# A change to a kernel

A Trainium2 kernel in Tile for eight cores. Each change is traced through the code before it is run; then its result is given, and at the end why.

## The inputs

From the reference program:

~~~python
D_MODEL = 1024
BATCH = 1
SEQ = 1024
DEPTH = 2
GRID_W = 64
CTX_LEN = 256
N_MIXERS = 2
POS_BASE = 10000.0
EPS = 1e-6
CONV_WIDTH = 31
CONV_PAD = CONV_WIDTH // 2
GLA_HEADS = 4
GLA_KEY_DIM = D_MODEL // 2
GLA_VAL_DIM = D_MODEL
GLA_HEAD_K = GLA_KEY_DIM // GLA_HEADS
GLA_HEAD_V = GLA_VAL_DIM // GLA_HEADS
GLA_GATE_RANK = 16
GLA_GATE_NORM = 16.0
GLA_CHUNK = 64
GLA_IN_DIM = 2 * GLA_KEY_DIM + 2 * GLA_VAL_DIM + 2 * GLA_GATE_RANK
MOE_GROUPS = 4
MOE_PER_GROUP = 8
MOE_EXPERTS = MOE_GROUPS * MOE_PER_GROUP
MOE_TOP_K = 2
MOE_FF = D_MODEL // 2
MOE_BLOCK = 128
N_CONV_LAYERS = (DEPTH + 1) // 2
N_GLA_LAYERS = DEPTH // 2
kernel_name = 'hybrid_conv_gla_hmoe_prefix_dit'
_drawn_inputs = setup_float32
def setup_float32(seed: int = 0) -> dict:
    key = jax.random.key(0)
    ks = iter(jax.random.split(key, 32))
    nrm = lambda shape, scale: jax.random.normal(next(ks), shape, jnp.float32) * scale
    d, l, lc, lg = D_MODEL, DEPTH, N_CONV_LAYERS, N_GLA_LAYERS
    e, f = MOE_EXPERTS, MOE_FF
    return {
        'x': nrm((BATCH, SEQ, d), 1.0),
        'c': nrm((BATCH, d), 1.0),
        'ctx': nrm((BATCH, CTX_LEN, d), 1.0),
        'c_ctx': nrm((d,), 1.0),
        'ada_w': nrm((l, d, 6 * d), 0.5 * d ** -0.5),
        'ada_b': nrm((l, 6 * d), 0.01),
        'norm_g': 1.0 + nrm((l, 2, d), 0.01),
        'final_g': 1.0 + nrm((d,), 0.01),
        'conv_pw1_w': nrm((lc, d, 2 * d), d ** -0.5),
        'conv_pw1_b': nrm((lc, 2 * d), 0.01),
        'conv_dw_w': nrm((lc, CONV_WIDTH, d), CONV_WIDTH ** -0.5),
        'conv_dw_b': nrm((lc, d), 0.01),
        'conv_ln_g': 1.0 + nrm((lc, d), 0.01),
        'conv_ln_b': nrm((lc, d), 0.01),
        'conv_pw2_w': nrm((lc, d, d), d ** -0.5),
        'conv_pw2_b': nrm((lc, d), 0.01),
        'gla_w_in': nrm((lg, d, GLA_IN_DIM), d ** -0.5),
        'gla_gk_up': nrm((lg, 2, GLA_GATE_RANK, GLA_KEY_DIM), GLA_GATE_RANK ** -0.5),
        'gla_gk_b': nrm((lg, 2, GLA_KEY_DIM), 0.1),
        'gla_head_g': 1.0 + nrm((lg, GLA_VAL_DIM), 0.01),
        'gla_w_o': nrm((lg, GLA_VAL_DIM, d), GLA_VAL_DIM ** -0.5),
        'moe_wg': nrm((l, d, MOE_GROUPS), d ** -0.5),
        'moe_bg': nrm((l, MOE_GROUPS), 0.01),
        'moe_wr': nrm((l, d, e), d ** -0.5),
        'moe_br': nrm((l, e), 0.01),
        'moe_w1': nrm((l, e, d, f), d ** -0.5),
        'moe_w3': nrm((l, e, d, f), d ** -0.5),
        'moe_w2': nrm((l, e, f, d), f ** -0.5),
    }
def setup_float32(seed=0):
    import zlib
    import numpy as np
    out = dict(_drawn_inputs(seed))
    spreads = {}
    factors = {'ctx': 4.592,
     'c_ctx': 6.733,
     'ada_b': 3.537,
     'norm_g': 5.117,
     'final_g': 5.743,
     'conv_pw1_b': 8.0,
     'conv_dw_b': 8.0,
     'conv_ln_g': 8.0,
     'conv_ln_b': 8.0,
     'conv_pw2_b': 8.0,
     'gla_gk_b': 5.562,
     'gla_head_g': 8.0,
     'moe_bg': 6.245,
     'moe_br': 7.661}
    for name, (base, spread) in spreads.items():
        noise = np.random.default_rng([zlib.crc32(name.encode()), seed]).standard_normal(out[name].shape)
        drawn = base * np.exp(spread * noise) if base else spread * noise
        out[name] = __import__('jax').numpy.asarray(drawn.astype(out[name].dtype))
    for name, factor in factors.items():
        out[name] = (out[name] * factor).astype(out[name].dtype)
    return out
def setup_inputs():
    return {k: jnp.asarray(v).astype(jnp.bfloat16) for k, v in setup_float32(0).items()}
~~~

## The kernel

This version passes the check below. Parts that the changes do not touch are left out, as marked.

~~~python
import numpy as np, math
from contextlib import ExitStack
import ml_dtypes
import concourse.bass as bass
from concourse import mybir
from concourse.kernels.custom_comms import mesh
AF = mybir.ActivationFunctionType
OP = mybir.AluOpType
F32 = mybir.dt.float32
BF = mybir.dt.bfloat16
FH = mybir.dt.float16
F32R = mybir.dt.float32r
U32 = mybir.dt.uint32
I32 = mybir.dt.int32
U16 = mybir.dt.uint16
AXL = mybir.AxisListType
# ... lines 17 to 22 stand in the diff
def input_shard_spec():
    return {"ada_w": (None, None, AX), "ada_b": (None, AX)}
def _tables():
    bf = ml_dtypes.bfloat16
    p = np.arange(128)
    ident = np.eye(128)
# ... lines 29 to 33 left out
    tb = np.concatenate([ident, upper, hilo], 1).astype(bf)
    s, t = p[:, None], p[None, :]
    gl = []
    for d in range(2):
        cum = ((s <= t) if d == 0 else (s >= t)).astype(float)
        ref = ((s <= 64) if d == 0 else (s >= 63)).astype(float)
        gl.append(np.stack([cum - ref, cum, 1.0 - cum, cum], 1))
    gl = np.stack(gl, 0).astype(bf)
    q = 256
    om = 1.0 / (10000.0 ** (np.arange(q, dtype=np.float32) / q)).astype(np.float32)
    r = np.arange(16, dtype=np.float32)[None, :] * om[:, None]
    c = np.arange(64, dtype=np.float32)[None, :] * om[:, None]
# ... lines 46 to 62 left out
def kernel(tc, ins, outs):
    nc = tc.nc
    V, S, G, T = nc.vector, nc.scalar, nc.gpsimd, nc.tensor
    es = ExitStack()
    with es, tc.manual_schedule(engines={ENG.SP, ENG.Activation}):
        _body(tc, nc, V, S, G, T, ins, outs, es)
def _body(tc, nc, V, S, G, T, ins, outs, es):
    pool = lambda n, bufs=1, st=es, **kw: st.enter_context(tc.sbuf_pool(name=n, bufs=bufs, **kw))
    cst = pool("cst")
    psA = es.enter_context(tc.psum_pool(name="psA", bufs=8))
# ... lines 73 to 78 stand in the diff
    def pa(name, cols=512):
        return psA.tile([128, cols], F32, tag="a", name=name)
    def pt(name, dt=None):
        return psA.tile([128, 1024], dt or BF, tag="a", name=name)
    def bl(ap, n):
        return ap.unsqueeze(2).to_broadcast([ap.shape[0], ap.shape[1], n])
    def bm(ap, k):
        return ap.unsqueeze(1).to_broadcast([ap.shape[0], k, ap.shape[1]])
# ... lines 87 to 90 left out
    es0 = ExitStack()
    es1 = ExitStack()
# ... lines 93 to 96 left out
    rd = nc.sync.dma_start
    tb = cst.tile([128, tb_np.shape[1]], BF, name="tb")
    nc.scalar.dma_start(out=tb[:], in_=tb_d[:, :])
    xo = c1.tile([128, 2, 1024], BF, name="xo")
    rd(out=xo[:, 0], in_=ins["x"][0, bass.ds(pid * 128, 128)])
    crow = c1.tile([16, 128], BF, name="crow")
    rd(out=crow[0:8, :], in_=ins["c"][0].rearrange("(k p) -> k p", p=128))
    rd(out=crow[8:16, :], in_=ins["c_ctx"][:].rearrange("(k p) -> k p", p=128))
    wad = [c1.tile([128, 8, 768], BF, name="wad0", tag="wad"), None]
    for k in range(4):
        rd(out=wad[0][:, 2 * k:2 * k + 2], in_=ins["ada_w"][0, 256 * k:256 * k + 256].rearrange("(k p) f -> p k f", p=128))
    rowa = c1.tile([60, 128], BF, name="rowa")
    nc.scalar.dma_start(out=rowa[16:28, :], in_=ins["ada_b"].rearrange("l (j p) -> (l j) p", p=128))
    nc.scalar.dma_start(out=rowa[28:60, :], in_=ins["norm_g"].rearrange("a b (k p) -> (a b k) p", p=128))
    nc.scalar.dma_start(out=rowa[0:16, :], in_=ins["conv_pw1_b"][0].rearrange("(k p) -> k p", p=128))
    tf = cst.tile([128, tf_np.shape[1]], F32, name="tf")
    nc.scalar.dma_start(out=tf[:], in_=tf_d[:, :])
    rd(out=xo[0:32, 1], in_=ins["ctx"][0, bass.ds(pid * 32, 32)])
    prown = c1.tile([128, 4, 2], F32, name="prown")
    rd(out=prown[:], in_=pro_d[bass.ds(pid, 1)].rearrange("o p k r -> (o p) k r"))
    ident, upper, hilo = tb[:, 0:128], tb[:, 128:256], tb[:, 256:276].rearrange("p (j c) -> p j c", c=2)
    pcol, eps = tf[:, 22:23], tf[:, 23:24]
    posc = tf[:, 32:288].rearrange("p (k c) -> p k c", k=4)
    idh = cst.tile([128, 128], FH, name="idh")
    V.tensor_copy(out=idh[:], in_=ident)
    W1 = c1.tile([128, 8, 2048], BF, name="W1")
    def load_w1(c, after=()):
        for h in range(2):
            o = 1024 * (1 - h) + 256 * c
            d = rd(out=W1[:, :, o:o + 256], in_=ins["conv_pw1_w"][0, :, o:o + 256].rearrange("(k p) f -> p k f", p=128))
# ... lines 127 to 131 left out
    def late_tables():
        for l in range(2):
            rd(out=wr[:, l, :, 0:4], in_=ins["moe_wg"][l].rearrange("(k p) f -> p k f", p=128))
            rd(out=wr[:, l, :, 4:36], in_=ins["moe_wr"][l].rearrange("(k p) f -> p k f", p=128))
            rd(out=wrb[:, l, 0:4], in_=ins["moe_bg"][l].partition_broadcast(128))
            rd(out=wrb[:, l, 4:36], in_=ins["moe_br"][l].partition_broadcast(128))
        rd(out=iota[:], in_=io_d[:, :])
        rd(out=shm_t[:], in_=sh_d[:, :])
        G.tensor_copy(out=wrf[:], in_=wr[:])
# ... lines 141 to 143 left out
    W13 = wmoe.tile([128, 4, 8, 1024], BF, name="W13")
    W2e = wmoe.tile([128, 4, 4, 1024], BF, name="W2e")
    def load_experts(l, es_, after=(), part=(0, 6)):
# ... lines 147 to 153 left out
    onesM = cst.tile([128, 128], BF, name="onesM")
    V.memset(onesM[:], 1.0 / 1024)
# ... lines 156 to 159 left out
    zrow = cst.tile([128, 256], FH, name="zrow")
    V.memset(zrow[:], 0.0)
# ... lines 162 to 165 left out
    def rstd(st, out, src, n, scale=1.0, bias=eps):
        t_ = st.tile([128, 160], F32, name="rs", tag="rstmp")
        S.activation(out=t_[:, 0:n], in_=src, func=AF.Ln, scale=scale, bias=bias)
        S.activation(out=out, in_=t_[:, 0:n], func=AF.Exp, scale=-0.5)
    def colmean(src, n, name):
        pm = pa(name)
        for k in range(8):
            T.matmul(pm[:, 0:n], lhsT=onesM[:], rhs=src[:, k, 0:n], start=(k == 0), stop=(k == 7))
        return pm
    nq = res.tile([128, 8, 160], BF, name="nq")
    nr = res.tile([128, 160], F32, name="nr")
    def norm_acc(n, wA=None):
        pn = pa("pnorm")
        pl = [pa("plog") for (a, b, v) in SEG if b <= n] if wA is not None else []
        def step(dt, cnt=1):
            S.activation(out=nq[:, dt:dt + cnt, 0:n], in_=xT_own[:, dt:dt + cnt, 0:n], func=AF.Square)
            for k in range(dt, dt + cnt):
                T.matmul(pn[:, 0:n], lhsT=onesM[:], rhs=nq[:, k, 0:n], start=(k == 0), stop=(k == 7))
                for p_, (a, b, v) in zip(pl, SEG):
                    T.matmul(p_[0:b - a, 0:36], lhsT=xT_own[:, k, a:b], rhs=wA[:, v, k], start=(k == 0), stop=(k == 7))
        return step, pn, pl
    def route_w(l, A, m, vs):
# ... lines 188 to 190 left out
        for v in range(vs):
            V.tensor_tensor(out=wA[:, v], in0=wrf[:, l], in1=bl(A[:, v], 36), op=OP.mult)
            V.tensor_tensor(out=wB[:], in0=wrf[:, l], in1=bl(m[:, v, 24:32], 36), op=OP.mult)
            pc = pa("pcr")
# ... lines 195 to 198 left out
    def norm_mod(pn, n, A, m, shofs, out, tmp, rdy=False, outc=None):
        if not rdy:
            rstd(res, nr[:, 0:n], pn[:, 0:n], n)
        r_ = nr
        V.tensor_tensor(out=tmp[:, :, 0:n], in0=xT_own[:, :, 0:n], in1=bm(r_[:, 0:n], 8), op=OP.mult)
        if n > 128:
            V.tensor_tensor(out=tmp[:, :, 128:n], in0=tmp[:, :, 128:n], in1=bl(A[:, 1], n - 128), op=OP.mult)
            V.tensor_tensor(out=outc if outc is not None else out[:, :, 128:n], in0=tmp[:, :, 128:n], in1=bl(m[:, 1, shofs:shofs + 8], n - 128), op=OP.add)
        for k in range(8):
            if k in (2, 5, 7):
                S.activation(out=out[:, k, 0:128], in_=tmp[:, k, 0:128], func=AF.Identity, scale=A[:, 0, k:k + 1], bias=m[:, 0, shofs + k:shofs + k + 1])
            else:
                V.tensor_scalar(out=out[:, k, 0:128], in0=tmp[:, k, 0:128], scalar1=A[:, 0, k:k + 1], scalar2=m[:, 0, shofs + k:shofs + k + 1], op0=OP.mult, op1=OP.add)
        return out
# ... lines 213 to 223 stand in the diff
    V.tensor_copy(out=pv[:, 0:60], in_=tp[:, 0:60])
    tp = pt("tpc")
    T.transpose(tp[:, 0:16], crow[:], ident[0:16, 0:16])
    ce = c1.tile([128, 16], F32, name="ce")
    S.activation(out=ce[:], in_=tp[:, 0:16], func=AF.Exp, scale=-1.0)
    V.tensor_scalar(out=ce[:], in0=ce[:], scalar1=1.0, scalar2=None, op0=OP.add)
    cs = c1.tile([128, 16], F32, name="cs")
    V.reciprocal(out=ce[:], in_=ce[:])
    V.tensor_tensor(out=cs[:], in0=tp[:, 0:16], in1=ce[:], op=OP.mult)
    s4 = res.tile([128, 8, 4], BF, name="s4")
    csv = cs[:].rearrange("p (v k) -> p k v", v=2)
    V.tensor_copy(out=s4[:, :, 0:2], in_=csv)
    V.tensor_tensor(out=s4[:, :, 2:4], in0=csv, in1=s4[:, :, 0:2], op=OP.subtract)
    xT_own = res.tile([128, 8, 160], F32, name="xTown")
    tp = pt("tpo")
    tpv = tp[:].rearrange("p (k t) -> p k t", k=8)
    for k in range(8):
        T.transpose(tpv[:, k], xo[:, 0, 128 * k:128 * k + 128], ident)
    for r in range(2):
        V.tensor_tensor(out=xT_own[:, 0:4, 64 * r:64 * r + 64], in0=tpv[:, 0:4, 64 * r:64 * r + 64], in1=bl(prown[:, :, r], 64), op=OP.add)
        V.tensor_tensor(out=xT_own[:, 4:8, 64 * r:64 * r + 64], in0=tpv[:, 4:8, 64 * r:64 * r + 64], in1=posc, op=OP.add)
    tp = pt("tpoc")
    tpv = tp[:].rearrange("p (k t) -> p k t", k=8)
    for k in range(8):
        T.transpose(tpv[:, k, 0:32], xo[0:32, 1, 128 * k:128 * k + 128], ident[0:32, 0:32])
    V.tensor_copy(out=xT_own[:, :, 128:160], in_=tpv[:, :, 0:32])
    def late_rows():
        tp = pt("tprows")
        T.transpose(tp[:, 0:66], rows[:], ident[0:66, 0:66])
        V.tensor_copy(out=pv[:, 60:126], in_=tp[:, 0:66])
    normg = pv[:, 28:60].rearrange("p (i k) -> p i k", k=8)
    finalg, lng, lnb, pw2b = pv[:, 60:68], pv[:, 68:76], pv[:, 76:84], pv[:, 84:92]
    mod = [None, None]
    def modulation(l):
        pm = pa(f"pmod{l}")
        pmv = pm[:, 0:24].rearrange("p (j c) -> p j c", c=4)
# ... lines 260 to 263 left out
        V.tensor_tensor(out=mt[:], in0=pmv[:, :, 2:4], in1=bl(pv[:, 16 + 6 * l:22 + 6 * l], 2), op=OP.add)
        mo = res.tile([128, 6, 2], F32, name=f"mo{l}")
        V.tensor_tensor(out=mo[:], in0=pmv[:, :, 0:2], in1=mt[:], op=OP.add)
        ma = res.tile([128, 8, 12], F32, name=f"ma{l}")
        mesh.tile_mesh_allgather_device(tc, ma[:], mo[:].rearrange("p j v -> p (j v)"), "R p f -> S p R f", replica_groups=RG)
# ... lines 269 to 273 left out
        for h in range(2):
# ... lines 275 to 277 left out
            av.append(a)
        return m, av, last
    acc = norm_acc(160)
# ... lines 281 to 288 left out
        rd(out=wad[1][:, 2 * k:2 * k + 2], in_=ins["ada_w"][1, 256 * k:256 * k + 256].rearrange("(k p) f -> p k f", p=128))
    rows = c1.tile([66, 128], BF, name="rows")
    rd(out=rows[0:8, :], in_=ins["final_g"][:].rearrange("(k p) -> k p", p=128))
    rd(out=rows[8:16, :], in_=ins["conv_ln_g"][0].rearrange("(k p) -> k p", p=128))
    rd(out=rows[16:24, :], in_=ins["conv_ln_b"][0].rearrange("(k p) -> k p", p=128))
    rd(out=rows[24:32, :], in_=ins["conv_pw2_b"][0].rearrange("(k p) -> k p", p=128))
    rd(out=rows[32:34, :], in_=ins["conv_dw_b"][0:1, bass.ds(pid * 128, 128)].to_broadcast([2, 128]))
    rd(out=rows[34:65, :], in_=ins["conv_dw_w"][0, :, bass.ds(pid * 128, 128)])
    rd(out=rows[65:66, :], in_=ins["conv_dw_b"][0:1, bass.ds(pid * 128, 128)])
# ... lines 298 to 305 left out
        S.copy(out=hh[:, 0, qs], in_=h1[:, qs])
        V.tensor_tensor(out=hh[:, 1, qs], in0=h1[:, qs], in1=hh[:, 0, qs], op=OP.subtract)
    bgh = c1.tile([128, 8], F32, name="bgh")
    V.tensor_scalar(out=bgh[:], in0=pv[:, 8:16], scalar1=0.5, scalar2=None, op0=OP.mult)
    us = c0.tile([128, 8, 2, 160], BF, name="us")
    glu = pool("glu", bufs=2, st=es0)
    for c in range(8):
# ... lines 313 to 318 left out
        S.activation(out=tg[:], in_=pg[:, 0:160], func=AF.Tanh, scale=0.5, bias=bgh[:, c:c + 1])
        ta = glu.tile([128, 160], F32, name="ta")
        V.tensor_scalar(out=ta[:], in0=pg[:, 160:320], scalar1=pv[:, c:c + 1], scalar2=None, op0=OP.add)
        tu = glu.tile([128, 160], F32, name="tu")
        V.scalar_tensor_tensor(out=tu[:], in0=tg[:], scalar=1.0, in1=ta[:], op0=OP.add, op1=OP.mult)
        S.copy(out=us[:, c, 0], in_=tu[:])
        V.tensor_tensor(out=us[:, c, 1], in0=tu[:], in1=us[:, c, 0], op=OP.subtract)
    ur = c0.tile([128, 8, 2, 160], BF, name="ur")
    mesh.tile_mesh_alltoall_device(tc, ur[:].rearrange("p s c t -> p s (c t)"), us[:].rearrange("p s c t -> p s (c t)"), replica_groups=RG)
    mod1, A1, _ = modulation(1)
# ... lines 329 to 331 left out
    V.tensor_scalar(out=dwp[:], in0=pv[:, 94:125], scalar1=0.5, scalar2=None, op0=OP.mult)
    dg = c0.tile([128, NPE, 128], BF, name="dg")
    for k in range(NPE):
        (V if k % 2 else G).tensor_scalar(out=dg[:, k], in0=ident, scalar1=dwp[:, k:k + 1], scalar2=None, op0=OP.mult)
    es0.close()
    c1 = pool("conv2", st=es1, reuse_waits="tile")
    big = pool("big", bufs=6, st=es1, reuse_waits="tile")
# ... lines 339 to 343 left out
    for i in range(2):
        (V.tensor_copy if i else S.copy)(out=U[:, i, 15:1039].rearrange("p (s t) -> p s t", s=8), in_=ur[:, :, i, 0:128])
        got = V.tensor_copy(out=U[:, i, 1069:1325].rearrange("p (s t) -> p s t", s=8), in_=ur[:, :, i, 128:160])
    for k in range(4):
        d = rd(out=W2s[:, 2 * k:2 * k + 2], in_=ins["conv_pw2_w"][0, 256 * k:256 * k + 256].rearrange("(k p) f -> p k f", p=128))
# ... lines 349 to 354 left out
    V.tensor_tensor(out=u32[:], in0=U[:, 0], in1=U[:, 1], op=OP.add)
    pd = [pa("pd0"), pa("pd1"), pa("pd2")]
    for k in range(NPE):
        for i in range(2):
            for ci, (o, w) in enumerate(((0, 512), (512, 512), (1054, 256))):
# ... lines 360 to 362 left out
    for k in range(k0, 31):
        pr = aP if k == k0 else bg()
        S.activation(out=pr[:, 0:1310], in_=u32[:, k:k + 1310], func=AF.Identity, scale=dwp[:, k:k + 1])
        if k > k0:
            G.tensor_tensor(out=aP[:, 0:1310], in0=aP[:, 0:1310], in1=pr[:, 0:1310], op=OP.add)
# ... lines 368 to 372 left out
            V.scalar_tensor_tensor(out=aD[:, 0:1310], in0=u32[:, k:k + 1310], scalar=dwp[:, k:k + 1], in1=aD[:, 0:1310], op0=OP.mult, op1=OP.add)
    V.tensor_tensor(out=aD[:, 0:1310], in0=aD[:, 0:1310], in1=aP[:, 0:1310], op=OP.add)
    va = bg()[:, 0:1280].rearrange("p (s t) -> p s t", s=8)
    for ci in range(2):
        V.tensor_tensor(out=va[:, 4 * ci:4 * ci + 4, 0:128], in0=pd[ci][:].rearrange("p (s t) -> p s t", s=4), in1=aD[:, 512 * ci:512 * ci + 512].rearrange("p (s t) -> p s t", s=4), op=OP.add)
# ... lines 378 to 383 stand in the diff
        got = (S.copy if q else V.tensor_copy)(out=vq[:, qs], in_=vb[:, qs])
    load_experts(0, (2,), [got])
    zero_out(0)
    load_experts(0, (3,))
    pm = colmean(vq, 160, "pmean")
# ... lines 389 to 391 left out
    for q in range(2):
        qs = slice(4 * q, 4 * q + 4)
        V.tensor_tensor(out=vc[:, qs], in0=vb[:, qs], in1=bm(pm[:, 0:160], 4), op=OP.subtract)
        S.activation(out=vq[:, qs], in_=vc[:, qs], func=AF.Square)
    pm = colmean(vq, 160, "pvar")
    rs = c1.tile([128, 160], F32, name="rs")
    rstd(c1, rs[:], pm[:, 0:160], 160)
# ... lines 399 to 402 left out
    for q in range(2):
        qs = slice(4 * q, 4 * q + 4)
        V.tensor_tensor(out=z[:, qs], in0=vc[:, qs], in1=bm(rs[:], 4), op=OP.mult)
        for k in range(4 * q, 4 * q + 4):
            V.tensor_scalar(out=z[:, k], in0=z[:, k], scalar1=lng[:, k:k + 1], scalar2=lnb[:, k:k + 1], op0=OP.mult, op1=OP.add)
        S.activation(out=ez[:, qs], in_=z[:, qs], func=AF.Tanh, scale=0.5)
        V.scalar_tensor_tensor(out=z[:, qs], in0=ez[:, qs], scalar=1.0, in1=z[:, qs], op0=OP.add, op1=OP.mult)
        S.copy(out=yy[:, 0, qs], in_=z[:, qs])
        V.tensor_tensor(out=yy[:, 1, qs], in0=z[:, qs], in1=yy[:, 0, qs], op=OP.subtract)
# ... lines 412 to 414 left out
    G.tensor_scalar(out=gh[:], in0=mod0[:, :, 16:24], scalar1=0.5, scalar2=None, op0=OP.mult)
    for (a, b, v) in SEG:
        G.tensor_tensor(out=gb[:, v], in0=mod0[:, v, 16:24], in1=pw2b, op=OP.mult)
        G.tensor_tensor(out=xT_own[:, :, a:b], in0=xT_own[:, :, a:b], in1=bl(gb[:, v], b - a), op=OP.add)
    def resid(ps, dt, m, gofs, n):
        for (a, b, v) in SEG:
            if b <= n:
                V.scalar_tensor_tensor(out=xT_own[:, dt, a:b], in0=ps[:, a:b], scalar=m[:, v, gofs + dt:gofs + dt + 1], in1=xT_own[:, dt, a:b], op0=OP.mult, op1=OP.add)
    acc = norm_acc(160, wA0)
    for dt in range(8):
        pm = pa("pw2")
        for i in range(2):
            for k in range(8):
                T.matmul(pm[:, 0:160], lhsT=W2s[:, k, 128 * dt:128 * dt + 128], rhs=yy[:, i, k], start=(i + k == 0), stop=(i == 1 and k == 7))
        if dt > 1:
            acc[0](dt - 2)
# ... lines 431 to 436 stand in the diff
        nt = 10 if hasc else 8
        nb = NBLK[l]
        with ExitStack() as st_:
# ... lines 440 to 445 stand in the diff
            tanhexp()
            pr = pa("prt")
            for (a, b, v) in segs:
                T.matmul(pr[0:b - a, v:v + 1], lhsT=nr[0:1, a:b], rhs=onesf[0:1, 0:1], start=True, stop=True)
            rt = st.tile([128, 2], F32, name="rt")
# ... lines 451 to 453 left out
            for (a, b, v) in segs:
# ... lines 455 to 457 left out
            V.tensor_reduce(out=gm[:], in_=L[:, :, 0:4], axis=AXL.X, op=OP.max)
            ge = st.tile([128, 2, 4], F32, name="ge")
            V.tensor_tensor(out=ge[:], in0=L[:, :, 0:4], in1=bl(gm[:], 4), op=OP.subtract)
# ... lines 461 to 464 left out
            V.tensor_reduce(out=gs[:], in_=ge[:], axis=AXL.X, op=OP.add)
            Lm = st.tile([128, 2, 32], F32, name="Lm")
            for v in range(2):
                V.tensor_tensor(out=Lm[:, v].rearrange("p (g e) -> p g e", g=4), in0=L[:, v, 4:36].rearrange("p (g e) -> p g e", g=4), in1=bl(pen[:, v], 8), op=OP.add)
            mx = st.tile([128, 2, 8], F32, name="mx")
            mi = st.tile([128, 2, 8], U32, name="mi")
            for v in range(2):
                V.max_with_indices(mx[:, v], mi[:, v], Lm[:, v])
            ms = st.tile([128, 2, 32], F32, name="ms")
            V.tensor_tensor(out=ms[:], in0=Lm[:], in1=bl(mx[:, :, 1], 32), op=OP.is_ge)
            ex = st.tile([128, 2, 32], F32, name="ex")
            V.tensor_tensor(out=ex[:], in0=Lm[:], in1=bl(mx[:, :, 0], 32), op=OP.subtract)
# ... lines 477 to 480 left out
            V.tensor_reduce(out=den[:], in_=ex[:], axis=AXL.X, op=OP.add)
# ... lines 482 to 485 left out
            for (a, b, v) in segs:
# ... lines 487 to 491 left out
            mesh.tile_mesh_alltoall_device(tc, Gr[:].rearrange("p s v c g -> p s (v c g)"), G2[:].rearrange("p s v c g -> p s (v c g)"), replica_groups=RG)
            tmp = st.tile([128, 8, 160], F32, name="tmpm")
            hb = st.tile([128, 8, 160], FH, name="hb")
            norm_mod(pn, n, A, m, 24, hb, tmp, True)
            Hd = drp.tile([128 * nt, 1024], FH, name=f"Hd{l}")
            hrow = st.tile([128, 2, 1024], FH, name="hrow")
            for (a, b, v) in segs:
                tp = pt("tph", FH)
                for k in range(8):
                    T.transpose(tp[0:b - a, 128 * k:128 * k + 128], hb[:, k, a:b], idh[:])
                S.copy(out=hrow[0:b - a, v], in_=tp[0:b - a, :])
# ... lines 503 to 514 stand in the diff
                pg = pa("psh")
                for q in range(2):
                    for r in range(4):
                        T.matmul(pg[:, 8 * q:8 * q + 8], lhsT=shm[0:32, r], rhs=Gr[0:32, 4 * q + r, 1].rearrange("p c e -> p (c e)"), start=(r == 0), stop=(r == 3))
                V.tensor_copy(out=Ga[:, 8:10].rearrange("p j c e -> p (j c e)"), in_=pg[:, 0:16])
            M = st.tile([128, 10, 4], BF, name="M")
            V.tensor_scalar(out=M[:, 0:nt], in0=Ga[:, 0:nt, 0], scalar1=0.0, scalar2=None, op0=OP.is_gt)
            Vt = st.tile([128, 10, 5], BF, name="Vt")
            V.tensor_copy(out=Vt[:, 0:nt, 0:2], in_=hilo[:, 0:nt])
            V.memset(Vt[:, 0:nt, 4], 1.0)
            with nc.allow_low_precision("one nonzero term per sum"):
                V.tensor_reduce(out=Vt[:, 0:nt, 2:4], in_=Ga[:, 0:nt], axis=AXL.X, op=OP.add)
            pp = pa("ppos")
            ppv = pp[:, 0:4 * nt].rearrange("p (j e) -> p j e", e=4)
            Mv = M[:, 0:nt].rearrange("p j e -> p (j e)")
            T.matmul(pp[:, 0:4 * nt], lhsT=upper, rhs=Mv, start=True, stop=False)
            for s in range(1, nt):
                T.matmul(pp[:, 4 * s:4 * nt], lhsT=ones[:], rhs=Mv[:, 0:4 * (nt - s)], start=False, stop=(s == nt - 1))
            pc = pa("pcnt")
            for j in range(nt):
                T.matmul(pc[:, 0:4], lhsT=ones[:], rhs=M[:, j], start=(j == 0), stop=(j == nt - 1))
            cnt = st.tile([128, 4], F32, name="cnt")
            V.tensor_copy(out=cnt[:], in_=pc[:, 0:4])
            nxc = st.tile([128, 4, 9], F32, name="nxc")
            V.tensor_tensor(out=nxc[:], in0=bl(cnt[:], 9), in1=bm(tf[:, 4:13], 4), op=OP.is_gt)
            nx = st.tile([128, 4], F32, name="nx")
            V.tensor_reduce(out=nx[:], in_=nxc[:], axis=AXL.X, op=OP.add)
# ... lines 542 to 548 left out
            gtv = gt[:, 0:nt]
            V.tensor_scalar(out=gtv, in0=ppv, scalar1=128.0, scalar2=None, op0=OP.is_ge)
            V.tensor_tensor(out=gtv, in0=gtv, in1=bm(de[:], nt), op=OP.mult)
            V.tensor_tensor(out=gtv, in0=gtv, in1=ppv, op=OP.add)
            V.tensor_tensor(out=gtv, in0=gtv, in1=bm(tf[:, 0:4], nt), op=OP.add)
            V.tensor_tensor(out=gtv, in0=gtv, in1=M[:, 0:nt], op=OP.mult)
# ... lines 555 to 560 stand in the diff
            V.tensor_reduce(out=ef[:, 0:9], in_=ecmp[:], axis=AXL.X, op=OP.add)
            V.tensor_scalar(out=ef[:, 0:9], in0=ef[:, 0:9], scalar1=3.0, scalar2=None, op0=OP.min)
            V.tensor_scalar(out=ef[:, 9:10], in0=xi[:, 4:5], scalar1=4.0, scalar2=None, op0=OP.add)
            eidx = st.tile([128, 10], I32, name="eidx")
            V.tensor_copy(out=eidx[:], in_=ef[:])
            Yd = Yds[l]
            def slots(g0, nk, name):
                oh = bk1.tile([128, nt, 128 * nk], BF, name="oh" + name, tag="oh")
                if g0 == 0:
                    src = gsl
                else:
                    src = bk1.tile([128, 10], F32, name="gsx")
                    V.tensor_scalar(out=src[:, 0:nt], in0=gsl[:, 0:nt], scalar1=float(-g0), scalar2=None, op0=OP.add)
                for j in range(nt):
                    V.tensor_scalar(out=oh[:, j], in0=iota[:, 0:128 * nk], scalar1=src[:, j:j + 1], scalar2=None, op0=OP.is_equal)
                pi = pa("pidx")
                piv = pi[:, 0:5 * nk].rearrange("p (b c) -> p b c", c=5)
                for b in range(nk):
                    for j in range(nt):
                        T.matmul(piv[:, b], lhsT=oh[:, j, 128 * b:128 * b + 128], rhs=Vt[:, j], start=(j == 0), stop=(j == nt - 1))
                c_ = bk1.tile([128, nk, 5], F32, name="c_" + name, tag="c_")
                V.tensor_copy(out=c_[:], in_=piv)
                i_ = bk1.tile([128, 2, nk], F32, name="i_" + name, tag="i_")
                V.scalar_tensor_tensor(out=i_[:, 0], in0=c_[:, :, 0], scalar=128.0, in1=c_[:, :, 1], op0=OP.mult, op1=OP.add)
                iu = bk1.tile([128, 2, nk], U32, name="iu" + name, tag="iu" + name)
                V.tensor_copy(out=iu[:, 0], in_=i_[:, 0])
                V.tensor_scalar(out=c_[:, :, 4], in0=c_[:, :, 4], scalar1=-4096.0, scalar2=4096.0, op0=OP.mult, op1=OP.add)
                V.tensor_tensor(out=i_[:, 1], in0=i_[:, 0], in1=c_[:, :, 4], op=OP.add)
                V.tensor_copy(out=iu[:, 1], in_=i_[:, 1])
                w_ = bk1.tile([128, nk], F32, name="w_" + name, tag="w_" + name)
                V.tensor_tensor(out=w_[:], in0=c_[:, :, 2], in1=c_[:, :, 3], op=OP.add)
                return iu, w_
            def gather(iu, b):
                xg = bk.tile([128, 1024], FH, name="xg")
                G.indirect_dma_start(out=xg[:], out_offset=None, in_=Hd[:], in_offset=bass.IndirectOffsetOnAxis(ap=iu[:, 0, b:b + 1], axis=0))
                return xg
            def wsl(W, e, k, o, w=512):
                return W[:, e, k, o:o + w] if isinstance(e, int) else W[:, bass.ds(e, 1), k, o:o + w].rearrange("p o f -> p (o f)")
            def up(xg, e):
                xgT = bk.tile([128, 8, 128], FH, name="xgT")
                tp = pt("tpg", FH)
                for k in range(8):
                    T.transpose(tp[:, 128 * k:128 * k + 128], xg[:, 128 * k:128 * k + 128], idh[:])
                V.tensor_copy(out=xgT[:].rearrange("p k t -> p (k t)"), in_=tp[:])
                p1, p3 = pa("p1"), pa("p3")
                dyn = not isinstance(e, int)
                e1 = bk.tile([128, 512], F32, name="e1")
                for p_, o in ((p1, 0), (p3, 512)):
                    if dyn:
                        for k in range(8):
                            T.matmul(p_[:], lhsT=xgT[:, k], rhs=wsl(W13, e, k, o), start=(k == 0), stop=(k == 7))
                    else:
                        for f in range(4):
                            for k in range(8):
                                T.matmul(p_[:, 128 * f:128 * f + 128], lhsT=wsl(W13, e, k, o + 128 * f, 128), rhs=xgT[:, k], start=(k == 0), stop=(k == 7))
# ... lines 616 to 649 stand in the diff
                for f in loads[2 * b:2 * b + 2 if b + 1 < nb else None]:
                    f(last)
                if b + 2 < nb:
# ... lines 653 to 690 stand in the diff
    hd_ = pid // 2
    dr_ = pid % 2
    win = ins["gla_w_in"][0]
    Wkv = gw.tile([128, 8, 384], BF, name="Wkv")
    Wq = gw.tile([128, 8, 128], BF, name="Wq")
# ... lines 696 to 701 left out
    def ld(out, in_):
        def go(after):
            gate(rd(out=out, in_=in_), after)
        return go
    loads = [ld(gmb[:], gl_d[bass.ds(dr_, 1)].rearrange("o s m t -> s (o m) t"))]
    for t_, off, wd, o in ((Wkv, 512, 128, 0), (Wkv, 1024, 256, 128), (Wq, 0, 128, 0)):
        loads.append(ld(t_[:, :, o:o + wd], win[:, bass.ds(hd_ * wd + off, wd)].rearrange("(k p) f -> p k f", p=128)))
    loads.append(ld(lrw[:], win[:, bass.ds(dr_ * 16 + 3072, 16)].rearrange("(k p) f -> p k f", p=128)))
    loads.append(ld(gku[:], ins["gla_gk_up"][0, bass.ds(dr_, 1), :, bass.ds(hd_ * 128, 128)].rearrange("o r f -> (o r) f")))
    loads.append(ld(gkb[:], ins["gla_gk_b"][0, bass.ds(dr_, 1), bass.ds(hd_ * 128, 128)]))
    for k in range(4):
        loads.append(ld(Wg[:, 2 * k:2 * k + 2], win[256 * k:256 * k + 256, 2048:3072].rearrange("(k p) f -> p k f", p=128)))
    loads.append(ld(hgr[:], ins["gla_head_g"][0].partition_broadcast(128)))
    gmt = gw.tile([128, 3, 128], F32R, name="gmt")
    onesr = gw.tile([128, 2], F32R, name="onesr")
    acc = moe(0, 160, A0[1], mod0, acc, cr0, lambda: norm_acc(160), loads)
    with gst:
        g0 = pool("gla0", st=gst)
        sst = ExitStack()
        g1 = pool("gla", st=sst)
        hb = g0.tile([128, 8, 128], FH, name="hbg")
        sg = g0.tile([128, 1024], F32, name="sg")
        ob = g0.tile([128, 8, 256], F32, name="ob")
        hA = g1.tile([128, 8, 8, 128], FH, name="hA")
        hC = g1.tile([128, 8, 256], FH, name="hC")
        Wgk = g1.tile([128, 8, 128], FH, name="Wgk")
        with ExitStack() as nst:
            gn = pool("glan", st=nst)
            tmp = gn.tile([128, 8, 160], F32, name="tmpn")
            hbc = gn.tile([128, 8, 32], FH, name="hbc")
            hCr = gn.tile([128, 8, 8, 32], FH, name="hCr")
            norm_mod(acc[1], 160, A1[0], mod1, 0, hb, tmp, outc=hbc[:])
            mesh.tile_mesh_allgather_device(tc, hCr[:].rearrange("p r k t -> p r (k t)"), hbc[:].rearrange("p k t -> p (k t)"), "R p f -> S p R f", replica_groups=RG)
            mesh.tile_mesh_allgather_device(tc, hA[:].rearrange("p r k t -> p r (k t)"), hb[:].rearrange("p k t -> p (k t)"), "R p f -> S p R f", replica_groups=RG)
            lrT = gn.tile([16, 1024], BF, name="lrT")
            tp = pt("tplr")
            for k in range(8):
                T.transpose(tp[0:16, 128 * k:128 * k + 128], lrw[:, k], ident)
            V.tensor_copy(out=lrT[:], in_=tp[0:16, :])
            for h in range(2):
                pk = pa("pgk")
# ... lines 743 to 746 left out
        wA1, cr1 = route_w(1, A1[1], mod1, 1)
        g2 = pool("gla2", bufs=2, st=sst, reuse_waits="tile")
        V.tensor_copy(out=gmt[:], in_=gmb[:, 0:3])
        V.tensor_copy(out=onesr[:], in_=ones[:, 0:2])
# ... lines 751 to 759 left out
        G.tensor_tensor(out=sg[:], in0=sg[:], in1=hgr[:], op=OP.mult)
# ... lines 761 to 797 left out
        def cums(c):
# ... lines 799 to 806 left out
            if c.lat:
                en = g2.tile([128, 128], F32, name="en")
                S.activation(out=en[:], in_=pe[:, 130:258], func=AF.Exp, scale=-1.0 / 16)
# ... lines 810 to 816 left out
        def state(c):
            i = c.i
            pkv = pa("pkv")
            if c.lat:
                T.matmul(pkv[:, 256:384], lhsT=c.qt[:, 2], rhs=c.qt[:, 0], start=True, stop=True)
                c.at = g2.tile([128, 128], F32R, name="at")
                V.tensor_tensor(out=c.at[:], in0=pkv[:, 256:384], in1=gmb[:, 3], op=OP.mult)
            T.matmul(pkv[:, 0:256], lhsT=c.kh[:], rhs=c.vt[:], start=True, stop=True)
            V.scalar_tensor_tensor(out=St[(i + 1) % 2][:], in0=St[i % 2][:], scalar=c.ee[:, 128:129], in1=pkv[:, 0:256], op0=OP.mult, op1=OP.add)
            if 0 < i < 9:
                Sn = g2.tile([128, 256], F32R, name="Sb")
                G.tensor_copy(out=Sn[:], in_=St[(i + 1) % 2][:])
                return Sn
        def outp(c, Sb):
            if c.lat:
                i = c.i
                po = pa("po")
                T.matmul(po[:, 0:256], lhsT=c.qt[:, 1], rhs=Sb[:], start=True, stop=False)
                T.matmul(po[:, 0:256], lhsT=c.at[:], rhs=c.vt[:], start=False, stop=True)
                dst = nc.scalar.snap((i - 2) + dr_ * (7 - 2 * (i - 2)))
                S.copy(out=ob[:, bass.ds(dst, 1)].rearrange("p o e -> p (o e)"), in_=po[:, 0:256])
# ... lines 838 to 859 left out
                c = n
        sst.close()
        g1 = pool("gla3", st=gst, reuse_waits="tile")
        oa = g1.tile([128, 8, 256], F32, name="oa")
        Wo = g1.tile([128, 8, 1024], BF, name="Wo")
# ... lines 865 to 870 stand in the diff
        og = g1.tile([128, 1024], FH, name="og")
        osq = g1.tile([128, 256], F32, name="osq")
        for h in range(4):
            V.tensor_tensor(out=o4[:, h], in0=oav[:, h, 0], in1=oav[:, h, 1], op=OP.add)
            S.activation(out=osq[:], in_=o4[:, h], func=AF.Square, accum_out=os_[:, h:h + 1])
        rstd(g1, os_[:], os_[:], 4, scale=4.0 / 256, bias=tf[:, 28:29])
        for h in range(4):
            V.scalar_tensor_tensor(out=og[:, 256 * h:256 * h + 256], in0=o4[:, h], scalar=os_[:, h:h + 1], in1=sg[:, 256 * h:256 * h + 256], op0=OP.mult, op1=OP.mult)
        tp = pt("tpog", FH)
        for k in range(8):
            T.transpose(tp[:, 128 * k:128 * k + 128], og[:, 128 * k:128 * k + 128], idh[:])
        ogT = g1.tile([128, 8, 128], FH, name="ogT")
        V.tensor_copy(out=ogT[:].rearrange("p k t -> p (k t)"), in_=tp[:])
        acc = norm_acc(128, wA1)
        for dt in range(8):
            pm = pa("pwo")
            for k in range(8):
                T.matmul(pm[:, 0:128], lhsT=Wo[:, k, 128 * dt:128 * dt + 128], rhs=ogT[:, k], start=(k == 0), stop=(k == 7))
            resid(pm, dt, mod1, 16, 128)
            if dt > 1:
# ... lines 891 to 910 stand in the diff
            (nc.sync if r % 2 else nc.scalar).dma_start(out=outs[0][0, 128 * r:128 * r + 128], in_=oall[:, r])
~~~

## The check

Each version is built for the chip and then run in the instruction-level simulator with its race detector on. The run must end, and the outputs must be finite and agree with the reference within bounds. A version can fail by a data race, a semaphore race, a deadlock, NaN or inf, wrong values, a read of memory that it has not written, or a refusal by the build. The simulator fills memory that was never written with NaN and refuses most reads of bytes that still belong to an earlier tile. Tile gives a tile its slot at its first write; tiles of one tag take their slots in the order in which the code first writes them, while other ready work may be reordered; a deadlock over slots is found when the kernel is built.

## Change 1, to the kernel above

~~~diff
--- before.py
+++ after.py
@@ -17,6 +17,7 @@
 RG = [list(range(8))]
 AX = ("core_a", "core_b", "hbm")
 ENG = mybir.EngineType
+DBG = None
 SEG = ((0, 128, 0), (128, 160, 1))
 NPE, NPL = 16, 5
 NBLK = (7, 5)
@@ -73,6 +74,11 @@
     drp = es.enter_context(tc.tile_pool(name="drp", bufs=1, space=bass.MemoryType.DRAM))
     pid = nc.partition_id()
     S.preload_act_table_set("natural_log_exp_and_others")
+    def dbg(name, ap):
+        if DBG is not None:
+            d = nc.dram_tensor("dbg_" + name, list(ap.shape), ap.dtype)
+            nc.sync.dma_start(out=d[tuple(slice(None) for _ in ap.shape)], in_=ap)
+            DBG.append(name)
     def gate(inst, *after):
         for a in after:
             tc.add_manual_dep(inst.ins, a.ins.name, mybir.DependencyInfo(mybir.DependencyClass.Sync, mybir.DependencyReason.DATA), reason="order of loads")
@@ -213,11 +219,12 @@
     Yds = []
     for l in range(2):
         nt = 10 - 2 * l
-        Yds.append(drp.tile([128 * nt, 1024], FH, name=f"Yd{l}"))
+        Yds.append([drp.tile([128 * nt, 512], FH, name=f"Yd{l}{h}") for h in range(2)])
     def zero_out(l):
         nt = 10 - 2 * l
-        for j in range(0, nt, 2):
-            rd(out=Yds[l][128 * j:128 * j + 256].rearrange("(p j) (q f) -> p (j q) f", p=128, f=256), in_=bm(zrow[:], 8))
+        for h in range(2):
+            for j, w in ((0, 4), (4, 4), (8, 2))[0:nt // 4 + (nt > 8)]:
+                rd(out=Yds[l][h][128 * j:128 * j + 128 * w].rearrange("(p j) (q f) -> p (j q) f", p=128, f=256), in_=bm(zrow[:], 2 * w))
     pv = res.tile([128, 128], F32, name="pv")
     tp = pt("tprowa")
     T.transpose(tp[:, 0:60], rowa[:], ident[0:60, 0:60])
@@ -378,6 +385,7 @@
     V.tensor_tensor(out=va[:, :, 128:160], in0=pd[2][:, 0:256].rearrange("p (s t) -> p s t", s=8), in1=aD[:, 1054:1310].rearrange("p (s t) -> p s t", s=8), op=OP.add)
     vb = bg()[:, 0:1280].rearrange("p (s t) -> p s t", s=8)
     mesh.tile_mesh_alltoall_device(tc, vb, va, replica_groups=RG)
+    dbg("vb", vb)
     vq = c1.tile([128, 8, 160], BF, name="vq")
     for q in range(2):
         qs = slice(4 * q, 4 * q + 4)
@@ -431,6 +439,7 @@
         resid(pm, dt, gh, 0, 160)
     acc[0](6)
     acc[0](7)
+    dbg("x1", xT_own[:])
     es1.close()
     def moe(l, n, A, m, acc, cr, nxt, loads=()):
         hasc = n > 128
@@ -440,6 +449,7 @@
             st = pool(f"moe{l}", st=st_)
             bk = pool(f"moeb{l}", bufs=2, st=st_)
             bk1 = pool(f"moec{l}", st=st_)
+            bkh = pool(f"moeh{l}", bufs=nb, st=st_)
             segs = SEG if hasc else SEG[:1]
             _, pn, pl = acc
             rstd(res, nr[:, 0:n], pn[:, 0:n], n)
@@ -503,12 +513,6 @@
             if hasc:
                 mesh.tile_mesh_allgather_device(tc, Hd[1024:1280], hrow[0:32, 1], "R p f -> S (R p) f", replica_groups=RG)
             mesh.tile_mesh_allgather_device(tc, Hd[0:1024], hrow[:, 0], "R p f -> S (R p) f", replica_groups=RG)
-            ri = st.tile([128, 2, 2], U32, name="ri")
-            rf = st.tile([128, 2, 2], F32, name="rf")
-            V.tensor_scalar(out=mi[:], in0=mi[:], scalar1=7, scalar2=None, op0=OP.bitwise_and)
-            for v, cnt in ((0, 128.0), (1, 32.0)):
-                V.tensor_scalar(out=rf[:, v], in0=mi[:, v, 0:2], scalar1=cnt, scalar2=pcol, op0=OP.mult, op1=OP.add)
-            V.tensor_copy(out=ri[:], in_=rf[:])
             Ga = st.tile([128, 10, 2, 4], BF, name="Ga")
             V.tensor_copy(out=Ga[:, 0:8], in_=Gr[:, :, 0])
             if hasc:
@@ -555,6 +559,7 @@
             gsl = st.tile([128, 10], F32, name="gsl")
             V.tensor_reduce(out=gsl[:, 0:nt], in_=gtv, axis=AXL.X, op=OP.add)
             V.tensor_scalar(out=gsl[:, 0:nt], in0=gsl[:, 0:nt], scalar1=-1.0, scalar2=None, op0=OP.add)
+            dbg(f"gsl{l}", gsl[:, 0:nt])
             ecmp = st.tile([128, 9, 4], F32, name="ecmp")
             V.tensor_tensor(out=ecmp[:], in0=bl(tf[:, 13:22], 4), in1=bm(xi[:, 1:5], 9), op=OP.is_ge)
             ef = st.tile([128, 10], F32, name="ef")
@@ -616,34 +621,38 @@
                     if o == 0:
                         S.activation(out=e1[:], in_=p1[:], func=AF.Tanh, scale=0.5)
                         V.scalar_tensor_tensor(out=e1[:], in0=e1[:], scalar=1.0, in1=p1[:], op0=OP.add, op1=OP.mult)
-                hd = bk.tile([128, 4, 128], FH, name="hd")
+                hd = (bk if dyn else bkh).tile([128, 4, 128], FH, name="hd", tag="hd")
                 last = V.tensor_tensor(out=hd[:].rearrange("p k t -> p (k t)"), in0=e1[:], in1=p3[:], op=OP.mult)
                 return hd, last
-            def down(hd, e, iu, w, b):
-                hdT = hd
-                if not isinstance(e, int):
-                    hdT = bk.tile([128, 4, 128], FH, name="hdT")
-                    tp = pt("tphd", FH)
-                    for k in range(4):
-                        T.transpose(tp[:, 128 * k:128 * k + 128], hd[:, k], idh[:])
-                    S.copy(out=hdT[:].rearrange("p k t -> p (k t)"), in_=tp[:, 0:512])
-                Y = bk.tile([128, 1024], FH, name="Y")
-                for h in range(2):
-                    py = pa("py")
-                    for k in range(4):
-                        T.matmul(py[:], lhsT=hdT[:, k], rhs=wsl(W2e, e, k, 512 * h), start=(k == 0), stop=(k == 3))
-                    if h:
-                        V.tensor_scalar(out=Y[:, 512:1024], in0=py[:], scalar1=w, scalar2=None, op0=OP.mult)
-                    else:
-                        S.activation(out=Y[:, 0:512], in_=py[:], func=AF.Copy, scale=w)
-                G.indirect_dma_start(out=Yd[:], out_offset=bass.IndirectOffsetOnAxis(ap=iu[:, 1, b:b + 1], axis=0), in_=Y[:], in_offset=None, bounds_check=128 * nt - 1, oob_is_err=False)
+            def flip(hd, e):
+                if isinstance(e, int):
+                    return hd
+                hdT = bkh.tile([128, 4, 128], FH, name="hdT", tag="hd")
+                tp = pt("tphd", FH)
+                for k in range(4):
+                    T.transpose(tp[:, 128 * k:128 * k + 128], hd[:, k], idh[:])
+                S.copy(out=hdT[:].rearrange("p k t -> p (k t)"), in_=tp[:, 0:512])
+                return hdT
+            def down(h, hdT, e, iu, w, b, odd):
+                Y = bk.tile([128, 512], FH, name="Y")
+                py = pa("py")
+                for k in range(4):
+                    T.matmul(py[:], lhsT=hdT[:, k], rhs=wsl(W2e, e, k, 512 * h), start=(k == 0), stop=(k == 3))
+                if odd:
+                    V.tensor_scalar(out=Y[:], in0=py[:], scalar1=w, scalar2=None, op0=OP.mult)
+                else:
+                    S.activation(out=Y[:], in_=py[:], func=AF.Copy, scale=w)
+                G.indirect_dma_start(out=Yd[h][:], out_offset=bass.IndirectOffsetOnAxis(ap=iu[:, 1, b:b + 1], axis=0), in_=Y[:], in_offset=None, bounds_check=128 * nt - 1, oob_is_err=False)
             def expert(b):
                 return b if b < 4 else nc.tensor.value_load(eidx[0:1, b - 4:b - 3], min_val=0, max_val=3)
             sl = [slots(0, 2, ""), None]
             xg = {0: gather(sl[0][0], 0), 1: gather(sl[0][0], 1)}
             sl[1] = slots(256, nb - 2, "r")
             pos = lambda b: (*sl[b > 1], b - 2 * (b > 1))
-            prev = None
+            prev, jobs = None, []
+            def first(hd, e, *at):
+                jobs.append((flip(hd, e), e, *at))
+                down(0, *jobs[-1], False)
             for b in range(nb):
                 e = expert(b)
                 hd, last = up(xg.pop(b), e)
@@ -653,38 +662,47 @@
                     iu, _, i_ = pos(b + 2)
                     xg[b + 2] = gather(iu, i_)
                 if prev:
-                    down(*prev)
+                    first(*prev)
                 iu, w_, i_ = pos(b)
                 prev = (hd, e, iu, w_[:, i_:i_ + 1], i_)
-            down(*prev)
+            first(*prev)
             total = nc.values_load(eidx[0:1, 9:10], min_val=4, max_val=13)
             with tc.If(total > nb):
                 for b in range(nb, 4 + nt - 1):
                     iu, w_ = slots(128 * b, 1, "x")
                     e = expert(b)
-                    down(up(gather(iu, 0), e)[0], e, iu, w_[:, 0:1], 0)
+                    hdT = flip(up(gather(iu, 0), e)[0], e)
+                    for h in range(2):
+                        down(h, hdT, e, iu, w_[:, 0:1], 0, h)
             lnexp()
-            Rl = drp.tile([1024, 1024], FH, name=f"Rl{l}")
-            mesh.tile_mesh_alltoall_device(tc, Rl[:], Yd[0:1024], "R (S p) f -> S (R p) f", replica_groups=RG, sizes=dict(S=8))
-            if hasc:
-                Rc = drp.tile([256, 1024], FH, name=f"Rc{l}")
-                mesh.tile_mesh_alltoall_device(tc, Rc[:], Yd[1024:1280], "R (S p) f -> S (R p) f", replica_groups=RG, sizes=dict(S=8))
-            Yg = bk1.tile([128, 2, 2, 1024], FH, name="Yg", tag="oh")
-            for (a, b, v) in segs:
-                for s in range(2):
-                    G.indirect_dma_start(out=Yg[0:b - a, v, s], out_offset=None, in_=(Rc if v else Rl)[:], in_offset=bass.IndirectOffsetOnAxis(ap=ri[0:b - a, v, s:s + 1], axis=0))
+            Rx = []
+            def exchange(h):
+                rx = []
+                for (a, b, v) in segs[::-1]:
+                    c, w = b - a, 8 * (b - a)
+                    R_ = W13[0:c, h, 4 * v:4 * v + 4].bitcast(FH).rearrange("p k (u f) -> p (k u) f", u=2)
+                    mesh.tile_mesh_alltoall_device(tc, R_, Yd[h][8 * a:8 * a + w], "R (S p) f -> S p R f", replica_groups=RG, sizes=dict(S=8))
+                    rx.append((a, b, R_))
+                Rx.append(rx)
+            exchange(0)
+            for i, job in enumerate(jobs):
+                down(1, *job, i % 2)
+            exchange(1)
             nacc = nxt()
             step = nacc[0]
             for dt in range(8):
                 pm = pa("pcomb")
-                for (a, b, v) in segs:
-                    for s in range(2):
-                        T.matmul(pm[:, a:b], lhsT=Yg[0:b - a, v, s, 128 * dt:128 * dt + 128], rhs=idh[0:b - a, 0:b - a], start=(s == 0), stop=(s == 1))
+                o = 128 * (dt % 4)
+                for (a, b, R_) in Rx[dt // 4]:
+                    for r in range(8):
+                        T.matmul(pm[:, a:b], lhsT=R_[:, r, o:o + 128], rhs=idh[0:b - a, 0:b - a], start=(r == 0), stop=(r == 7))
                 resid(pm, dt, m, 40, n)
-                if dt > 1:
+                if dt in (2, 3, 6, 7):
                     step(dt - 2)
-            step(6)
-            step(7)
+                if dt in (3, 7):
+                    step(dt - 1)
+                    step(dt)
+            dbg(f"x2{l}", xT_own[:, :, 0:n])
             return nacc
     gst = ExitStack()
     gw = pool("gw", st=gst)
@@ -865,6 +883,7 @@
         for k in range(4):
             nc.scalar.dma_start(out=Wo[:, 2 * k:2 * k + 2], in_=ins["gla_w_o"][0, 256 * k:256 * k + 256].rearrange("(k p) f -> p k f", p=128))
         mesh.tile_mesh_alltoall_device(tc, oa[:], ob[:], replica_groups=RG)
+        dbg("oa", oa[:])
         o4 = g1.tile([128, 4, 256], F32, name="o4")
         oav = oa[:].rearrange("p (h d) e -> p h d e", d=2)
         os_ = g1.tile([128, 4], F32, name="os_")
@@ -891,20 +910,28 @@
                 acc[0](dt - 2)
         acc[0](6)
         acc[0](7)
-    acc = moe(1, 128, A1[1], mod1, acc, cr1, lambda: norm_acc(128))
-    with ExitStack() as fst:
-        f1 = pool("fin", st=fst)
-        l_ = f1.tile([128, 128], F32, name="fl")
-        rstd(f1, l_[:], acc[1][:, 0:128], 128)
-        xf = f1.tile([128, 8, 128], F32, name="xf")
-        V.tensor_tensor(out=xf[:], in0=xT_own[:, :, 0:128], in1=bm(l_[:], 8), op=OP.mult)
-        xb = f1.tile([128, 8, 128], BF, name="xb")
-        V.tensor_tensor(out=xb[:], in0=xf[:], in1=bl(finalg, 128), op=OP.mult)
-        tp = pt("tpf")
-        for k in range(8):
-            T.transpose(tp[:, 128 * k:128 * k + 128], xb[:, k], ident)
+        dbg("x3", xT_own[:, :, 0:128])
+    pst = ExitStack()
+    f1 = pool("fin", st=pst)
+    idf = f1.tile([128, 128], F32, name="idf")
+    V.tensor_copy(out=idf[:], in_=ident)
+    def final_acc():
+        pn = pa("pnf")
+        px = [pa("pxf") for h in range(2)]
+        def step(dt):
+            S.activation(out=nq[:, dt, 0:128], in_=xT_own[:, dt, 0:128], func=AF.Square)
+            T.matmul(pn[:, 0:1], lhsT=nq[:, dt, 0:128], rhs=onesM[:, 0:1], start=(dt == 0), stop=(dt == 7))
+            xf = f1.tile([128, 128], F32, name="xf", bufs=2)
+            G.tensor_scalar(out=xf[:], in0=xT_own[:, dt, 0:128], scalar1=finalg[:, dt:dt + 1], scalar2=None, op0=OP.mult)
+            T.transpose(px[dt // 4][:, 128 * (dt % 4):128 * (dt % 4) + 128], xf[:], idf[:])
+        return step, pn, px
+    with pst:
+        _, pn, px = moe(1, 128, A1[1], mod1, acc, cr1, final_acc)
+        l_ = f1.tile([128, 1], F32, name="fl")
+        rstd(f1, l_[:], pn[:, 0:1], 1)
         orow = f1.tile([128, 1024], BF, name="orow")
-        V.tensor_copy(out=orow[:], in_=tp[:])
+        S.activation(out=orow[:, 0:512], in_=px[0][:], func=AF.Copy, scale=l_[:])
+        V.tensor_scalar(out=orow[:, 512:1024], in0=px[1][:], scalar1=l_[:], scalar2=None, op0=OP.mult)
         oall = f1.tile([128, 8, 1024], BF, name="oall")
         mesh.tile_mesh_allgather_device(tc, oall[:], orow[:], "R p f -> S p R f", replica_groups=RG)
         for r in range(8):
~~~

### Trace

1. Hunks in diff order.
- `DBG = None` and `dbg(...)`: the body runs only when `DBG is not None`. The calls for `vb`, `x1`, `gsl`, `x2`, `oa` and `x3` emit nothing.
- `Yds`/`zero_out`: each layer's DRAM tile becomes two halves `[128*nt, 512]`; the zeroing loop changes.
- `moe` pools: new `bkh`, `bufs=nb`; `NBLK = (7, 5)` gives 7 and 5.
- Row indices `ri`, `rf` and the edit of `mi` are removed.
- `up`: `hd` comes from `bk` (bufs 2) when `dyn`, else from `bkh`, tag `"hd"`.
- `down` splits into `flip` (a `bkh` tile, tag `"hd"`) and `down(h, ...)`, with `Y` now `[128, 512]`.
- `jobs`/`first`: half 0 in the main loop, half 1 after the `If`.
- `exchange(h)`: all-to-all into a view of `W13`; the combine sums eight sources.
- Final norm: `final_acc` replaces `norm_acc(128)`; pool `fin` opens before `moe(1)`.

2. Does `zero_out` cover every row? For nt=10 the slice is `[0:2+1]`, with widths 4, 4, 2, so 10 blocks. For nt=8 it is `[0:2]`, 8 blocks. At j=8, w=2 the view is rows 1024 to 1280, `(p j)(q f)` with j=2, q=2, giving [128, 4, 256], and `bm(zrow[:], 4)` is [128, 4, 256]. For w=4 both sides are [128, 8, 256]. The step of j (512) is twice that of q (256), so `(j q)` merges. All rows are covered.

3. Does a sum over all eight cores equal the old gather of two? The old `ri` used `mi & 7` as the source core, so a token's two experts sit on two cores and each core holds at most one row for it. Every other row stays zero from `zero_out`. Empty slots get index + 4096 and fall to `bounds_check=128 * nt - 1`. The sum therefore equals the old result. The lines that call `zero_out(1)` are left out; the `zero_out(0)` call is printed.

4. Shapes of `exchange`. For h=0, v=0: `W13[0:128, 0, 0:4]` is [128, 4, 1024] BF, the same width as FH, split with u=2 into [128, 8, 512]. The source is `Yd[0][0:1024]`, `R (S p) f` with p=128. For v=1: `W13[0:32, 0, 4:8]` gives [32, 8, 512], source `Yd[0][1024:1280]`, p=32. These agree. Is an expert weight overwritten while needed? Half 1's `down` reads only `W2e`, and the last printed `up` reads of `W13` are traced before `exchange(0)`, so Tile sees an ordinary write after reads. The reload of `W13` for layer 1 is in lines left out.

5. Live tiles in `bkh`, tag `"hd"`, for l=0 (nb=7, seven slots). Trip b=0: `expert(0)` is an int, so `up` takes `bkh` tile 1, and `prev` is set. b=1: tile 2; `first(*prev)` calls `flip`, which returns the same `hd`, and `down(0, ...)` reads it. b=2 and b=3: tiles 3 and 4. b=4: `value_load`, so `hd` comes from `bk`; its `flip`, called on trip b=5, writes `bkh` tile 5. Block 5's flip gives tile 6. The trailing `first(*prev)` for block 6 gives tile 7. That is 4 + 3 = 7 tiles in 7 slots, and `jobs` holds all seven.

6. When may tile 1 be released? Its last reader is `down(1, *job, i % 2)` at i=0, in the loop after `exchange(0)`. A tile's release depends on all its accessors, so none of the seven is free before its half-1 matmuls have run.

7. What asks for an eighth tile in between? In the `If`, `for b in range(nb, 4 + nt - 1)` runs b=7 to 12, and each trip has `hdT = flip(up(gather(iu, 0), e)[0], e)`. Here b ≥ 4, so `e` is a loaded value and `flip` does not return early. It executes `bkh.tile([128, 4, 128], FH, name="hdT", tag="hd")` and writes it with `S.copy`. This block is built whatever `total` is at run time, so tile 8 needs a slot while tiles 1 to 7 hold all of them.

8. Could the scheduler run the half-1 reader of tile 1 before the `If`, freeing a slot? That `down(1, ...)` takes `py = pa("py")`, tag `"a"` in `psA`. Tiles of one tag are first written in code order, and the `If` body first writes many `"a"` tiles ahead of it (`pidx`, `tpg`, `p1`, `p3`, `tphd`, `py`). The `If` is also scheduled as a discrete unit. So the matmul that frees tile 1 must follow the first writes of `"a"` tiles inside the `If`, and the `If` cannot complete until tile 8 has a slot. The cycle closes: tile 8 waits for tile 1's release, that waits for job 0's half-1 matmul, and that waits for the `If`.

9. Does layer 1 escape? nb=5: four static tiles plus one flip for b=4 fill five slots, and the `If` runs b=5 to 10 with six further flips. The same cycle appears. `bk` tag `"hd"` is another pool and gives no relief. The old `hdT` was in `bk` with two slots, and each was consumed by its own `down` before the next blocks, so the old code had no such holding.

10. Remaining places. Step order in the combine: dt=2 gives step 0; dt=3 gives 1, 2, 3; dt=6 gives 4; dt=7 gives 5, 6, 7. `resid` precedes each use. Each `pcomb` column range starts at r=0 and stops at r=7; the second segment (columns 128 to 160) opens only after the first has finished, so cleared written-bits do no harm.

11. Final norm: `pn[:, 0:1]` takes lhsT = squares [128, 128] and a [128, 1] mean column, giving tokens on partitions. `px` are two separate F32 banks, each holding four 128-column transposes with an F32 identity. `G.tensor_scalar` touches SBUF only. `S.activation` and `V.tensor_scalar` read PSUM with a [128, 1] scale. `finalg` and `idf` are written earlier. The PSUM page of the Trainium skill forbids GpSimd any PSUM operand, and none is given. No fault here.

12. Weighing: the slot cycle in `bkh` does not depend on data and exists in both layers; it is met when the kernel is scheduled, before any simulated value. No printed operand is plainly illegal ahead of it. The forecast is a deadlock found at build, with tile 8 of tag `"hd"` inside the `If` waiting on `jobs` consumed only after it.

Verdict before the run: it deadlocks (chance of passing: 5 in 100).

### Result

The version deadlocked.

~~~text
concourse.bass_interp.DeadlockException: Deadlock detected!
Tile hdT_2246 (needed by I-2163, BassTileConditionalBlock from kernel.py::670) is waiting for a slot of tag 'hd' of pool 'moeh0' (bufs=7); all of that tag's slots are held by hdT_2055, hdT_2115, hdT_2132, hd_1649, hd_1737, hd_1835, hd_1933.
If the tiles on a line above must be live at the same time, raise bufs= for their tag or give some of them another tag.
Core 0, ins I-2818, InstLoadActFuncSet from kernel.py::169 deadlocked waiting for instruction I-2163, BassTileConditionalBlock from kernel.py::670 to start in instruction I-2818
Core 0, ins I-2820, InstRemoteDMABroadcastHostgenTriggerAnt from custom_comms/mesh.py::135 deadlocked waiting for instruction I-2445, InstMatmult from kernel.py::616 to complete in instruction I-2820
Core 0, ins I-2820, InstRemoteDMABroadcastHostgenTriggerAnt from custom_comms/mesh.py::135 deadlocked waiting for instruction I-2231, InstMatmult from kernel.py::616 to complete in instruction I-2820
Core 0, ins I-2820, InstRemoteDMABroadcastHostgenTriggerAnt from custom_comms/mesh.py::135 deadlocked waiting for instruction I-2345, InstMatmult from kernels/tile_o
~~~

## Trying a fix

Steps 5 to 8 found this fault. hdT_2246 is step 7's eighth tile; the four hd and three hdT tiles listed are step 5's seven, held for jobs. A repair must take the If's flips out of moeh0; bk's tag "hd" is free again by then.

~~~diff
--- before.py
+++ after.py
@@ -625,8 +625,8 @@
                 last = V.tensor_tensor(out=hd[:].rearrange("p k t -> p (k t)"), in0=e1[:], in1=p3[:], op=OP.mult)
                 return hd, last
-            def flip(hd, e):
+            def flip(hd, e, to=bkh):
                 if isinstance(e, int):
                     return hd
-                hdT = bkh.tile([128, 4, 128], FH, name="hdT", tag="hd")
+                hdT = to.tile([128, 4, 128], FH, name="hdT", tag="hd")
                 tp = pt("tphd", FH)
                 for k in range(4):
@@ -672,5 +672,5 @@
                     iu, w_ = slots(128 * b, 1, "x")
                     e = expert(b)
-                    hdT = flip(up(gather(iu, 0), e)[0], e)
+                    hdT = flip(up(gather(iu, 0), e)[0], e, bk)
                     for h in range(2):
                         down(h, hdT, e, iu, w_[:, 0:1], 0, h)
~~~

The deferred jobs keep exactly nb slots of bkh in both layers. Inside the If, each trip writes hd and then hdT into the two slots of bk's tag "hd"; the transposes free the first and both calls of down free the second, so no wait points past the block. No space is added. A second fault could still show: the receive views in W13, expert values kept across the If, or a left-out reload. These leave moderate doubt. Chance of passing: 77 in 100.

The patched version passed the check.

The message named only layer 0's pool; the patch moves the `If`'s flips in both layers, and the run that passed shows no slot cycle left in either. The patched version was not run on a chip. The patch cures the fault for the check and keeps the split halves. It gives up some room for overlap, since `hd` and `hdT` of one trip now share two slots. "A repair must take the If's flips out of moeh0" is false: a separate tag in `bkh` would also give the eighth tile a slot.

## Why change 1 failed

The deciding rule is Tile's: a tile's slot is free only after its last reader. A request written before that reader, and unable to be scheduled after it, must find another slot. The message names the slot; the order of the first writes of tag `"a"` and the `If` as one unit come from the rules for tiles and conditional blocks. Before the change each `down` read a tile of `bk`, the static `hd` or an `hdT` made in that call, and was its last reader, so none of them had a reader left after the `If`.

On a chip. The build stops while the instructions are being ordered, so no program exists and nothing reaches a chip.

The trace in hindsight. Step 7 decided it, with the count of step 5 and the ordering of step 8. Step 10 says "the second segment (columns 128 to 160) opens only after the first has finished". `exchange` walks `segs[::-1]`, so 128 to 160 opens first and 0 to 128 follows; the step's conclusion stands. Step 3's "so a token's two experts sit on two cores" rests on the left-out lines that likely build `pen`, not on `mi & 7` alone. Step 11's "written earlier" for `finalg` rests on an unseen call of `late_rows`. The patched version passed with the combine, the views of `W13` and the final norm as the change wrote them; that run tested them together and none of them alone.

To carry over. When a change keeps tiles of one tag in one pool alive until a later read, count the slots against every further request for that tag written in between, including those in an `If` body, unless the read that frees a slot can be scheduled before the request.
